# A change to a kernel

A Trainium2 kernel in raw Bass. Each change is traced through the code before it is run; then its result is given, and at the end why.

## The inputs

From the reference program:

~~~python
D_MODEL = 1024
BATCH = 1
SEQ = 1024
DEPTH = 1
D_HEAD = 64
H_SB = 8
H_DSA = 8
H_IDX = 8
D_IDX = 32
SB_W = H_SB * D_HEAD
DSA_W = H_DSA * D_HEAD
IDX_QW = H_IDX * D_IDX
IN_COLS = 3 * SB_W + 3 * DSA_W + IDX_QW + D_IDX + H_IDX + 2 * D_MODEL
D_FF = 4 * D_MODEL
N_META = 16
BLOCK_Q = 128
K_SEL_MAX = 256
ROPE_THETA = 500000.0
RMS_EPS = 1e-6
kernel_name = "hybrid_stickbreak_dsa_gated"
_drawn_inputs = setup_inputs
def setup_inputs(seed: int = 0) -> dict:
    key = jax.random.key(seed)
    ks = jax.random.split(key, 16)
    nrm = lambda k, shape, scale: jax.random.normal(k, shape, jnp.float32) * scale
    return {
        "x": nrm(ks[0], (BATCH, SEQ, D_MODEL), 1.0),
        "meta_tokens": nrm(ks[1], (N_META, D_MODEL), 1.0),
        "w_in": nrm(ks[2], (DEPTH, D_MODEL, IN_COLS), D_MODEL ** -0.5),
        "b_gate": nrm(ks[3], (DEPTH, 2 * D_MODEL), 0.1),
        "w_branch_sb": nrm(ks[4], (DEPTH, SB_W, D_MODEL), SB_W ** -0.5),
        "w_branch_dsa": nrm(ks[5], (DEPTH, DSA_W, D_MODEL), DSA_W ** -0.5),
        "w_out": nrm(ks[6], (DEPTH, D_MODEL, D_MODEL), D_MODEL ** -0.5),
        "g_mix_pre": 1.0 + nrm(ks[7], (DEPTH, D_MODEL), 0.02),
        "g_mix_post": 1.0 + nrm(ks[8], (DEPTH, D_MODEL), 0.02),
        "w_mlp_in": nrm(ks[9], (DEPTH, D_MODEL, D_FF), D_MODEL ** -0.5),
        "w_mlp_out": nrm(ks[10], (DEPTH, D_FF, D_MODEL), D_FF ** -0.5),
        "g_mlp_pre": 1.0 + nrm(ks[11], (DEPTH, D_MODEL), 0.02),
        "g_mlp_post": 1.0 + nrm(ks[12], (DEPTH, D_MODEL), 0.02),
    }
def setup_inputs(seed=0):
    import zlib
    import numpy as np
    out = dict(_drawn_inputs(seed))
    spreads = {}
    factors = {'g_mix_post': 30.502, 'g_mlp_pre': 38.498, 'g_mlp_post': 63.238}
    for name, (base, spread) in spreads.items():
        noise = np.random.default_rng([zlib.crc32(name.encode()), seed]).standard_normal(out[name].shape)
        drawn = base * np.exp(spread * noise) if base else spread * noise
        out[name] = __import__('jax').numpy.asarray(drawn.astype(out[name].dtype))
    for name, factor in factors.items():
        out[name] = (out[name] * factor).astype(out[name].dtype)
    return out
~~~

## The kernel

This version passes the check below. Parts that the changes do not touch are left out, as marked.

~~~python
import itertools
from contextlib import ExitStack
import numpy as np
import concourse.bass as bass
from concourse import mybir
F32, F32R, BF16, I32 = mybir.dt.float32, mybir.dt.float32r, mybir.dt.bfloat16, mybir.dt.int32
ALU, ACT = mybir.AluOpType, mybir.ActivationFunctionType
ds = bass.ds
P = 128
D = 1024
SEQ = 1024
META = 16
T = META + SEQ
KT = D // P
H, DH = 8, 64
# ... lines 16 to 19 left out
NB = SEQ // P
# ... lines 21 to 23 left out
KEYS = [META + P * (i + 1) for i in range(NB)]
# ... lines 25 to 33 left out
UNITS = [("iA", 0), ("iB", 0), ("iC", 0), ("rq", 0), ("rk", 0)]
UNITS += [(kind, p) for p in range(4) for kind in ("k", "q", "v")]
UNITS += [("nq", p) for p in range(3)] + [("nk", p) for p in range(3)]
UNITS += [("v", p) for p in range(4, 8)] + [("g", p) for p in range(2 * KT)]
U_STEP = 11
assert len(UNITS) == U_BRANCH
SB, DS = 0, 1
ROPED = ("iA", "rq", "rk")
THIRDS = [(0, 348), (348, 696), (696, T)]
HALVES = [(META, META + HALF), (META + HALF, T)]
CHUNK = [(u, c0, c1) for u, (kind, p) in enumerate(UNITS) for c0, c1 in (HALVES if kind in ("iB", "rq", "q", "nq", "g") else THIRDS)]
NC_ALL = len(CHUNK)
FIRST_CHUNK = [min(n for n in range(NC_ALL) if CHUNK[n][0] == u) for u in range(U_BRANCH)]
LAST_CHUNK = [max(n for n in range(NC_ALL) if CHUNK[n][0] == u) for u in range(U_BRANCH)]
NC_STEP = FIRST_CHUNK[U_STEP]
ROPE_NO = {n: k for k, n in enumerate(n for n in range(NC_ALL) if UNITS[CHUNK[n][0]][0] in ROPED)}
LO_NO = {n: k for k, n in enumerate(n for n in range(NC_ALL) if UNITS[CHUNK[n][0]][0] not in ("v", "g"))}
CPU = {"iA": LAST_CHUNK[0] + 1}
STORES = []
for n_ in range(NC_ALL):
    kind_ = UNITS[CHUNK[n_][0]][0]
    dmas_ = {"iA": 8, "iC": 4, "v": 1, "g": 1}.get(kind_, 2)
    STORES.append(dmas_ + (STORES[n_ - 2] if n_ >= 2 else 0))
def even_chunks(keys):
    n = -(-keys // HALF)
    step = -(-keys // (2 * n)) * 2
    return [(c * step, min((c + 1) * step, keys)) for c in range(n)]
ZCH = [even_chunks(keys) for keys in KEYS]
CH = [(i, c0, c1) for i in range(1, NB) for c0, c1 in ZCH[i]]
NCH = len(CH)
def groups(i):
    tiles = [(0, META, 0)] + [(c + 1, P, META + c * P) for c in range(i + 1)]
    return [tiles[g:g + 4] for g in range(0, len(tiles), 4)]
BLOCKS = (7, 0, 6, 1, 5, 2, 4, 3)
PAIRS = ((6, 7), (0, 1), (4, 5), (2, 3))
PT_A, PT_B = 17 * P, 9 * P
def pair_of(j):
    t, g, i = JOBS[j]
    return 4 * g + next(n for n, p in enumerate(PAIRS) if i in p)
def pt_at(i, slot):
    if (i, slot) in ((7, 8), (3, 4)):
        return 2 * P * slot
    return 2 * P * slot + P * (i % 2)
def pieces(g):
    h, cuts = 8 * g, []
    for n, (start, halves) in enumerate(((5, 2), (7, 1), (9, 2), (11, 1))):
        e, o = PAIRS[n]
        slots = list(range(o + 2))
        if halves == 2:
            m = (len(slots) + 1) // 2
            cuts += [(h + start, 1, 4 * g + n, slots[:m]), (h + start + 1, 0, 4 * g + n, slots[m:])]
        else:
            cuts += [(h + start, 0, 4 * g + n, slots)]
    return cuts
# ... lines 88 to 93 stand in the diff
PRODUCTS = [[[], []] for _ in range(NJ + 5)]
PRODUCT_END = {}
for g_ in range(2 * H):
    for step_, part_, k_, slots_ in pieces(g_):
        PRODUCTS[step_][part_].append((k_, slots_))
        PRODUCT_END[k_] = step_
OUT_AT = [[k_ for k_, step_ in PRODUCT_END.items() if step_ == j_] for j_ in range(NJ + 6)]
TPN, TP_BANK = {}, []
def tp_take(key, j):
    TPN[key] = len(TP_BANK)
    TP_BANK.append(min((4, 5, 6), key=lambda b: max([n for n, x in enumerate(TP_BANK) if x == b], default=-1)))
for half_ in range(2):
    tp_take(("v", 0, half_), 0)
for j_ in range(NJ + 3):
    if 2 <= j_ < NJ + 2:
        for g_ in range(len(groups(JOBS[j_ - 2][2]))):
            tp_take(("p", j_ - 2, g_), j_)
    if j_ % NB == 4 and j_ // NB + 1 < 2 * H:
        for half_ in range(2):
            tp_take(("v", j_ // NB + 1, half_), j_)
    if j_ in PAIR_AT:
        for half_ in range(2):
            tp_take(("r", PAIR_AT.index(j_), half_), j_)
R_GROUPS = sorted(n_ for key_, n_ in TPN.items() if key_[0] == "r")
SB_GROUPS = sorted(n_ for key_, n_ in TPN.items() if key_[0] == "p" and key_[1] < NJ // 2 and key_[2] < 2)
SB_NO = {n_: k_ for k_, n_ in enumerate(SB_GROUPS)}
HI_NO = [n_ - sum(r_ < n_ for r_ in R_GROUPS + SB_GROUPS) for n_ in range(len(TP_BANK))]
DVE_NO = [n_ - sum(r_ < n_ for r_ in SB_GROUPS) for n_ in range(len(TP_BANK))]
SB_LAST = [SB_NO.get(TPN["p", j_, min(1, len(groups(JOBS[j_][2])) - 1)]) for j_ in range(NJ)]
TP_PREV = [max([m_ for m_ in range(n_) if TP_BANK[m_] == b_], default=None) for n_, b_ in enumerate(TP_BANK)]
W_AT = FIRST_CHUNK[3] + 1
INDEX_AT = [[[] for _ in range(KT)] for _ in range(NC_STEP)]
slots_ = [(n_, k_) for n_ in range(FIRST_CHUNK[4], NC_STEP) for k_ in range(KT)]
for m_ in range(HI * NCH):
    n_, k_ = slots_[m_ * len(slots_) // (HI * NCH)]
    INDEX_AT[n_][k_].append(m_)
def work(j):
    keys = [KEYS[JOBS[x_][2]] if 0 <= x_ < NJ else 0 for x_ in (j, j - 2)]
    return 0.89 * keys[0] + 0.9 * keys[1] + 245 * sum(len(x_[1]) for part_ in PRODUCTS[j] for x_ in part_) + 600
def dve_work(j):
    return 3.5 * KEYS[JOBS[j - 1][2]] + 300 if j >= 1 else 0
STEPS = NJ // 2
left_ = [(n_, k_) for n_ in range(NC_STEP, NC_ALL) for k_ in range(KT)]
cost_ = lambda n: 3 * (CHUNK[n][2] - CHUNK[n][1]) * 0.4435
per_step = (sum(cost_(n_) for n_, _ in left_) + sum(work(j_) for j_ in range(STEPS))) / STEPS
FILL, due_, spent_ = [], 0.0, 0.0
for j_ in range(NJ + 5):
    parts_ = []
    for part_ in range(2):
        if j_ < STEPS:
            due_ += (per_step - work(j_)) / 2
        got_ = []
        while left_ and j_ < STEPS and (spent_ < due_ or (j_ == STEPS - 1 and part_ == 1)):
            got_.append(left_.pop(0))
# ... lines 148 to 153 left out
END_STEP = {CHUNK[n_][0]: j_ for j_ in range(NJ + 5) for part_ in ENDS[j_] for n_ in part_}
END_STEP.update({u_: -1 for u_ in range(U_STEP)})
HEAD_UNITS = [[5 + 3 * (g_ // 2) + k_ for k_ in range(3)] for g_ in range(H)]
HEAD_UNITS += [[3, 4] + list(range(17, 23)) + [23 + g_ // 2] for g_ in range(H)]
# ... lines 158 to 160 left out
SEARCH = [[max(0.0, dve_step - dve_work(j_)) / 2] * 2 if j_ < SEARCH_STEPS else [0.0, 0.0] for j_ in range(NJ + 6)]
# ... lines 162 to 164 left out
LAST_SUM = [max(3, 7, key=o_.index) for o_ in ORDER]
# ... lines 166 to 193 left out
B_STEPS = [(j_, part_) for j_ in range(RELOAD[3] + 6, NJ - 2) for part_ in range(2)]
B_FILL = [[[], []] for _ in range(NJ + 6)]
for n_ in range(4 * PARTS):
    j_, part_ = B_STEPS[n_ * len(B_STEPS) // (4 * PARTS)]
    B_FILL[j_][part_].append(divmod(n_, 4))
B_ENDS = [[[m_ for m_, h_ in part_ if h_ == 3] for part_ in parts_] for parts_ in B_FILL]
B_STARTS = [[m_ for part_ in parts_ for m_, h_ in part_ if h_ == 0] for parts_ in B_FILL]
# ... lines 201 to 219 left out
def build(nc, x, meta, w_units, b_gate, g_pre, g_post, g_mlp_pre, g_mlp_post, ident, strict, fill,
          rope_i, rope_d, out):
    with ExitStack() as ctx:
# ... lines 223 to 230 left out
        q_d, k_d = [scratch(f"q_d{t}", 2, H * DH, SEQ) for t in range(2)], [scratch(f"k_d{t}", 2, H * DH, T) for t in range(2)]
        v_d, iq_d, ik_d = scratch("v_d", 2 * H * DH, T), scratch("iq_d", 2, HI * DI, SEQ), scratch("ik_d", 2, DI, T)
        def head_rows(d, half, g):
            if g < H:
                return d[SB][half, g * DH:(g + 1) * DH, :]
            return d[DS][half].rearrange("(d h) t -> h d t", h=H)[g - H]
        g_d, o_d = scratch("g_d", 2 * D, SEQ), scratch("o_d", H, 2 * DH, SEQ)
# ... lines 238 to 402 left out
        with ExitStack() as st:
# ... lines 404 to 420 left out
            or_in, or_sum, or_hi, or_lo = sem("f_orin"), sem("f_orsum"), sem("f_orhi"), sem("f_orlo")
# ... lines 422 to 436 left out
            def o_part(k):
                return bk[7 if k < 4 * H or k % 2 == 0 else 1][:, 0:2 * P]
# ... lines 439 to 441 left out
            def sum_col(j):
                t, g, i = JOBS[j]
                return 128 + 16 * ((g - H) // 2) + 2 * i + g % 2
            block = st.enter_context(nc.Block())
            @block.sync
            def _(sp):
# ... lines 448 to 487 left out
                                     iq_d[g % 2].rearrange("(d h) t -> h d t", h=HI)[h]).then_inc(qi_in[h], 16)
                def load_head(g):
                    s = g % 2
                    if g >= 2:
                        sp.wait_ge(z_ready, Z_END[8 * (g - 1) - 1])
                        sp.wait_ge(tp_ready, TPN["v", g - 1, 1] + 1)
                    elif g == 1:
                        sp.wait_ge(tp_ready, TPN["v", 0, 1] + 1)
                        sp.wait_ge(s_ready, HI * NCH)
                    for half in range(2):
                        rows = slice(64 * half, 64 * half + 64)
                        sp.dma_start(q_st[s][rows].bitcast(F32), head_rows(q_d, half, g)).then_inc(q_in[s], 16)
                        sp.dma_start(k_hi[s][rows].bitcast(F32), head_rows(k_d, 0, g)).then_inc(q_in[s], 16)
                        sp.dma_start(k_lo[s][rows].bitcast(F32), head_rows(k_d, 1, g)).then_inc(q_in[s], 16)
                    sp.dma_start(v_raw[0:DH, :], v_d[g * DH:(g + 1) * DH, 0:T // 2 + 8]).then_inc(v_in, 16)
                    sp.dma_start(v_raw[DH:P, 0:T // 2 - 8], v_d[g * DH:(g + 1) * DH, T // 2 + 8:T]).then_inc(v_in, 16)
                def spill(k):
                    sp.wait_ge(o_free, k + 1)
                    sp.dma_start(o_d[k // 4, :, pair_cols(k)], o_st[:, k % 2]).then_inc(o_spilled[k % 2], 16)
                sp.dma_start(rp_cos[:], rope_i[0]).then_inc(tab_in, 16)
                sp.dma_start(rp_sin[:], rope_i[1]).then_inc(tab_in, 16)
                for u in range(U_STEP):
                    load_unit(sp, u + 2, u % 2)
                    if u == 1:
                        sp.wait_ge(rope_r, CPU["iA"])
                        sp.dma_start(rp_cos[:], rope_d[0]).then_inc(tab_in, 16)
                        sp.dma_start(rp_sin[:], rope_d[1]).then_inc(tab_in, 16)
                    for n in range(FIRST_CHUNK[u], LAST_CHUNK[u] + 1):
                        if n == FIRST_CHUNK[3]:
                            for v in range(3):
                                in_dram(v)
                            for g in range(4):
                                sp.dma_start(ki[32 * g:32 * g + 32].bitcast(F32), ik_d[g // 2]).then_inc(ki_in, 16)
                            load_qi(0)
                        store(n)
                        if 0 <= n - FIRST_CHUNK[3] < HI - 1:
                            load_qi(n - FIRST_CHUNK[3] + 1)
                    if u == 8:
                        for v in (5, 6, 7):
                            in_dram(v)
                        load_head(0)
                def load_gate(m):
                    u, k, c = part_at(m)
                    sp.dma_start(gate_sb[:, m % 2], g_d[k * P:(k + 1) * P, c * HALF:(c + 1) * HALF]).then_inc(gate_sb_in[m % 2], 16)
                def store_part(m):
                    u, k, c = part_at(m)
                    sp.wait_ge(part_gated, m + 1)
                    sp.dma_start(m1_d[k * P:(k + 1) * P, c * HALF:(c + 1) * HALF], m1_st[:, m % 2]).then_inc(m1_out[m % 2], 16)
                    if m + 2 < PARTS:
                        load_gate(m + 2)
                for j in range(NJ + 5):
                    for u in STARTS[j]:
                        load_unit(sp, u + 2, u % 2)
                    for m in B_STARTS[j]:
# ... lines 542 to 556 stand in the diff
                    if j % NB == 1 and j // NB + 1 < 2 * H:
                        g = j // NB + 1
                        for u in HEAD_UNITS[g]:
# ... lines 560 to 565 stand in the diff
                                sp.wait_ge(o_spilled[s], 16 * 4 * (p + 1))
                            if p == 0:
                                in_dram(U_BRANCH - 1)
                            else:
                                sp.wait_ge(or_lo, p)
                            for half in range(2):
                                for g in range(2):
                                    sp.dma_start(o_raw[half][DH * g:DH * g + DH], o_d[2 * p + g, DH * half:DH * half + DH, :]).then_inc(or_in, 16)
            @block.gpsimd
            def _(pool):
                def rest_chunk(n):
                    u = CHUNK[n][0]
                    if n in LO_NO:
                        b, w = n % 2, CHUNK[n][2] - CHUNK[n][1]
                        pool.wait_ge(hi_evac, n + 1)
                        pool.tensor_tensor(stage_lo[:, b, 0:w], stage_lo[:, b, 0:w].bitcast(F32), stage_hi[:, b, 0:w].bitcast(F32),
                                           ALU.subtract).then_inc(lo_evac, 1)
                    if n == LAST_CHUNK[u]:
                        rest_unit(pool, u + 2, u % 2)
                def rest_turned(j):
                    for k, tiles in enumerate(groups(JOBS[j][2])[:2]):
                        raw = a_buf[:, j % 3, 512 * k:512 * k + len(tiles) * P].rearrange("p (c k) -> p c k", c=len(tiles))
                        pool.wait_ge(sb_hi, SB_NO[TPN["p", j, k]] + 1)
                        pool.tensor_tensor(pt_of(pt_lo, j, tiles), raw, pt_of(pt_hi, j, tiles).bitcast(F32), ALU.subtract).then_inc(sb_lo, 1)
                for u in range(U_STEP):
                    rest_unit(pool, u + 2, u % 2)
                for j in range(STEPS + 2):
                    for n in ENDS[j][0]:
                        rest_chunk(n)
                    if j >= 2:
                        rest_turned(j - 2)
                    for n in ENDS[j][1]:
                        rest_chunk(n)
                for j in range(NJ // 2 + 1, NJ + 6):
                    for p in range(4):
                        if j == RELOAD[p] + 1:
                            pool.wait_ge(or_in, 64 * (p + 1))
                            pool.tensor_tensor(o_raw[0][:], o_raw[0][:], o_raw[1][:], ALU.add).then_inc(or_sum, 1)
                        if j == RELOAD[p] + 3:
                            pool.wait_ge(or_hi, p + 1)
                            pool.tensor_tensor(o_lo[:, p, :], o_raw[0][:], o_hi[:, p, :].bitcast(F32), ALU.subtract).then_inc(or_lo, 1)
                    for p in range(3):
                        if j == PAIR_AT[p]:
                            pool.wait_ge(op_hi, p + 1)
                            pool.tensor_tensor(o_lo[:, 4 + p, :], o_pair[p][:], o_hi[:, 4 + p, :].bitcast(F32), ALU.subtract).then_inc(op_lo, 1)
                    for m in B_ENDS[j][0] + B_ENDS[j][1] if j < NJ + 5 else []:
                        if m % 4 == 3:
                            u = part_at(m)[0]
                            rest_unit(pool, u + 2, u % 2)
            @block.tensor
            def _(pe):
                def bank_read(n):
                    kind = UNITS[CHUNK[n][0]][0]
                    if kind in ("v", "g") or n >= NC_STEP:
# ... lines 620 to 637 left out
                def branch_part(m, h):
                    u, k, c = part_at(m)
                    if h == 0:
                        if m == 0:
                            pe.wait_ge(or_lo, 4)
                            bank_read(NC_ALL - 2 + NC_ALL % 2)
                        else:
                            pe.wait_ge(part_gated, m)
                        pe.wait_ge(lo_done, u + 1)
                    for n, (w, a) in enumerate(((w_hi, o_hi), (w_hi, o_lo), (w_lo, o_hi))):
                        mm = pe.matmul(bk[0][:], w[:, u % 2, 4 * (k % 2) + h, :], a[:, h, c * HALF:(c + 1) * HALF], start=h == 0 and n == 0,
                                       stop=h == 3 and n == 2)
                    if h == 3:
                        mm.then_inc(part_mm, 1)
# ... lines 652 to 697 left out
                def turn(j):
# ... lines 699 to 701 left out
                    else:
                        pe.wait_ge(exp_done, j + 1 - NJ // 2)
                    for k, tiles in enumerate(groups(i)):
                        n = TPN["p", j, k]
                        turn_bank(n)
                        for m, (slot, r, col) in enumerate(tiles):
                            mm = pe.transpose(bk[TP_BANK[n]][0:r, m * P:(m + 1) * P], a_buf[:, j % 3, col:col + r], idf[:])
                        mm.then_inc(tp_ready, 1)
                def turn_sums(p):
                    pe.wait_ge(r_spread, p + 1)
                    for half in range(2):
                        n = TPN["r", p, half]
                        turn_bank(n)
                        for m in range(4):
                            i = 4 * half + m
                            mm = pe.transpose(bk[TP_BANK[n]][:, m * P:(m + 1) * P], r_wide[:, i * P:(i + 1) * P], idf[:])
                        mm.then_inc(tp_ready, 1)
                def product(k, slots):
                    g, (e, o) = k // 4, PAIRS[k % 4]
                    hi, lo = pt_hi[k % 2], pt_lo[k % 2]
                    first, last = slots[0] == 0, slots[-1] == o + 1
                    if first and k == 4 * H + 1:
                        bank_read(NC_ALL - 2 + (1 + NC_ALL) % 2)
                    elif first and k:
                        pe.wait_ge(o_free, k if k <= 4 * H else k - 1)
                    for slot in slots:
                        for i in (e, o):
                            if slot % 4 == 0 and slot < i + 2:
                                n = TPN["p", 8 * g + BLOCKS.index(i), slot // 4]
                                if n in SB_NO:
                                    pe.wait_ge(sb_lo, SB_NO[n] + 1)
                                else:
                                    pe.wait_ge(tp_free, DVE_NO[n] + 1)
                        r = META if slot == 0 else P
                        if slot <= e + 1:
                            dst, cols = o_part(k), slice(2 * P * slot, 2 * P * slot + 2 * P)
                        else:
                            dst, cols = o_part(k)[:, P:2 * P], slice(pt_at(o, slot), pt_at(o, slot) + P)
                        for w in (hi, lo):
                            mm = pe.matmul(dst, v_hl[0:r, g % 2, slot, :], w[0:r, cols], start=slot == 0 and w is hi,
                                           stop=slot == o + 1 and w is lo)
                    if last:
                        mm.then_inc(pv_done, 1)
                for n in range(NC_STEP):
                    for kt in range(KT):
                        project(n, kt)
                        if n == W_AT and kt == 0:
                            pe.wait_ge(hi_evac, LAST_CHUNK[2] + 1)
                            for i in range(NB):
                                mm = pe.transpose(bk[7][:, i * HI:(i + 1) * HI], w_t[:, i * P:(i + 1) * P], idf[0:HI, 0:HI])
                            mm.then_inc(wt_t, 1)
                        for m in INDEX_AT[n][kt]:
                            if m == 0:
                                pe.wait_ge(ki_in, 64)
                            index_score(m)
                pe.wait_ge(s_relu, HI * NCH)
                pe.wait_ge(z_tp, 3)
                values(0)
# ... lines 760 to 771 stand in the diff
                        values(j // NB + 1)
                    if j in PAIR_AT:
# ... lines 774 to 779 stand in the diff
                        product(k, slots)
            def value_parts(g, half, n, part):
                d, m = slice(DH * part, DH * part + DH), 5 - half
                src = bk[TP_BANK[n]][:, 0:m * DH].rearrange("p (c d) -> p c d", c=m)
                return (slice(None), g % 2, slice(5 * half, 5 * half + m), d), src
            @block.scalar
            def _(act):
                def evacuate(n):
                    u, c0, c1 = CHUNK[n]
                    kind, p = UNITS[u]
                    b, w = n % 2, c1 - c0
                    act.wait_ge(pj_done, n + 1)
                    if kind in ROPED:
                        r = ROPE_NO[n]
                        if r:
                            act.wait_ge(rope_r, r)
                        act.copy(rp_swp[0:64, 0:w], pj[b][64:P, 0:w])
                        act.copy(rp_swp[64:P, 0:w], pj[b][0:64, 0:w]).then_inc(swapped, 1)
                    if n >= 2:
                        act.wait_ge(stored[b], 16 * STORES[n - 2])
                    if kind in ROPED:
                        act.wait_ge(rope_r, ROPE_NO[n] + 1)
                        act.copy(stage_hi[:, b, 0:w], rp_t1[:, 0:w]).then_inc(hi_evac, 1)
                    elif kind == "v":
                        act.copy(stage_hi[:, b, 0:w].bitcast(F32), pj[b][:, 0:w]).then_inc(hi_evac, 1)
                    elif kind == "g":
                        act.activation(stage_hi[:, b, 0:w].bitcast(F32), pj[b][:, 0:w], ACT.Sigmoid, bias=bg[:, p:p + 1]).then_inc(hi_evac, 1)
                    else:
                        if kind == "iC":
                            m0 = max(c0, META)
                            act.copy(w_t[:, m0 - META:c1 - META], pj[b][96:96 + HI, m0 - c0:w])
                        if u >= U_STEP:
                            act.copy(stage_lo[:, b, 0:w].bitcast(F32), pj[b][:, 0:w])
                        act.copy(stage_hi[:, b, 0:w], pj[b][:, 0:w]).then_inc(hi_evac, 1)
                    if n == LAST_CHUNK[u]:
                        round_unit(act, u + 2, u % 2, (u + 2) // 2)
                def relu(m):
                    _, c0, c1 = CH[m % NCH]
                    act.wait_ge(s_ready, m + 1)
                    if m >= 4:
                        act.wait_ge(s_acc, m - 3)
                    act.activation(relu_b[:, m % 4, 0:c1 - c0], bk[2 + m % 4][:, 0:c1 - c0], ACT.Relu).then_inc(s_relu, 1)
                def sticks(j):
                    t, g, i = JOBS[j]
                    keys = KEYS[i]
                    for m, (c0, c1) in enumerate(ZCH[i]):
                        z = Z_END[j] - len(ZCH[i]) + m
                        src = bk[2 + z % 2][:, 0:c1 - c0]
                        act.wait_ge(z_ready, z + 1)
                        if m == 0 and j >= 3:
                            act.wait_ge(tp_ready, TPN["p", j - 3, len(groups(JOBS[j - 3][2])) - 1] + 1)
                            act.wait_ge(sb_lo, SB_LAST[j - 3] + 1)
                        act.activation(a_buf[:, j % 3, c0:c1], src, ACT.Sigmoid, scale=DH ** -0.5)
                        if m == 0 and j >= 2:
                            act.wait_ge(a_done, j - 1)
# ... lines 835 to 867 left out
                def output(k):
                    g = k // 4
                    act.wait_ge(pv_done, k + 1)
                    if g < H:
# ... lines 872 to 874 left out
                    else:
                        r = DH * (g % 2)
                        act.copy(o_pair[(g - H) // 2][r:r + DH, pair_cols(k)], o_part(k)[0:DH]).then_inc(top_done, 1)
# ... lines 878 to 900 left out
                for j in range(NJ + 5):
                    if j < NJ and JOBS[j][0] == SB:
# ... lines 903 to 907 left out
                    for m in B_ENDS[j][0]:
                        next_unit(m)
                    if 2 <= j < NJ + 2:
                        round_weights(j - 2)
                    if j % NB == 4 and j // NB + 1 < 2 * H:
                        round_values(j // NB + 1)
                    if j < NJ and JOBS[j][0] == DS:
# ... lines 915 to 917 left out
                    for m in B_ENDS[j][1]:
                        next_unit(m)
                    for p in range(4):
                        if j == RELOAD[p] + 3:
                            reload(p)
                    if j > NJ // 2 and j % 16 == 0:
                        spread((j - NJ // 2) // 16 - 1)
                    for k in OUT_AT[j]:
                        output(k)
                    for p in range(3):
                        if j == PAIR_AT[p]:
                            round_pair(p)
            @block.vector
            def _(dve):
# ... lines 932 to 969 left out
                def select():
# ... lines 971 to 1052 left out
                    for b in range(NB):
                        d0 = SOFF[b] + KEYS[b] - P
                        part = sc[:, d0:d0 + P] if b else mask0[:, KEYS[0] - P:KEYS[0]]
                        op(dve.tensor_tensor(part, part, fill_f[:], ALU.add))
# ... lines 1057 to 1067 left out
                def logits(j):
# ... lines 1069 to 1071 left out
                    if j - 2 < NJ // 2:
                        dve.wait_ge(a_done, j - 1)
                    else:
                        dve.wait_ge(exp_done, j - 1 - NJ // 2)
# ... lines 1076 to 1088 left out
                def scale_pair(p):
                    if p < 3:
                        dve.wait_ge(o_free, 4 * H + 8 * (p + 1))
                    else:
                        dve.wait_ge(or_lo, 4)
                    for half in range(2):
                        n = TPN["r", p, half]
                        src, cols = bk[TP_BANK[n]][:], slice(half * HALF, (half + 1) * HALF)
                        dve.wait_ge(tp_ready, n + 1)
                        if p < 3:
                            dve.tensor_tensor(o_pair[p][:, cols], o_pair[p][:, cols], src, ALU.mult).then_inc(tp_free, 1)
                        else:
                            dve.wait_ge(m1_out[half], 16 * KT)
                            dve.tensor_copy(r_last[:, cols], src).then_inc(tp_free, 1)
                def rest_weights(j):
                    t, g, i = JOBS[j]
                    for k, tiles in enumerate(groups(i)):
                        n, m = TPN["p", j, k], len(tiles)
                        if n in SB_NO:
                            continue
                        dve.wait_ge(tp_hi, HI_NO[n] + 1)
                        dve.tensor_tensor(pt_of(pt_lo, j, tiles), bk[TP_BANK[n]][:, 0:m * P].rearrange("p (c k) -> p c k", c=m), pt_of(pt_hi, j, tiles).bitcast(F32),
                                          ALU.subtract).then_inc(tp_free, 1)
                def rest_values(g):
                    for half in range(2):
                        n = TPN["v", g, half]
                        dve.wait_ge(tp_hi, HI_NO[n] + 1)
                        dst, src = value_parts(g, half, n, 1)
                        dve.tensor_tensor(v_hl[dst], src, v_hl[value_parts(g, half, n, 0)[0]].bitcast(F32), ALU.subtract).then_inc(tp_free, 1)
                def gate_part(m):
                    dve.wait_ge(gate_sb_in[m % 2], 16 * (m // 2 + 1))
                    if m >= 2:
                        dve.wait_ge(m1_out[m % 2], 16 * (m // 2))
                    dve.wait_ge(part_mm, m + 1)
                    dve.tensor_tensor(m1_st[:, m % 2], bk[0][:], gate_sb[:, m % 2], ALU.mult).then_inc(part_gated, 1)
                def add_bottom(k):
                    g, r = k // 4, DH * (k // 4 % 2)
                    dst = o_pair[(g - H) // 2][r:r + DH, pair_cols(k)]
                    dve.wait_ge(top_done, k + 1 - 4 * H)
                    dve.tensor_tensor(dst, dst, o_part(k)[DH:P], ALU.add).then_inc(o_free, 1)
                for n in range(NC_STEP):
                    for kt in range(KT):
                        if n == W_AT and kt == 0:
                            dve.wait_ge(wt_t, 1)
                            dve.tensor_copy(w_tok[:], bk[7][:, 0:NB * HI]).then_inc(wt_done, 1)
                            dve.wait_ge(wt_done, 1)
                        for m in INDEX_AT[n][kt]:
                            accumulate(m)
                    rest(n)
                dve.wait_ge(s_relu, HI * NCH)
                for q in range(3):
                    dve.memset(bk[4 + q][:], 0.0).then_inc(z_tp, 1)
                for q in range(2):
                    dve.memset(n_buf[:, q, T:T + 1], 1.0).then_inc(n_one, 1)
                dve.wait_ge(n_one, 2)
                rest_values(0)
                search, spent, due = select(), 0.0, 0.0
                for j in range(NJ + 6):
                    if 1 <= j < NJ + 1 and JOBS[j - 1][0] == SB:
                        stick(j - 1)
                    if j > NJ // 2 and j % 16 == 0:
                        reciprocals((j - NJ // 2) // 16 - 1)
                    if j < NJ and JOBS[j][0] == DS:
                        logits(j)
                    if j < NJ + 5:
                        for n in ENDS[j][0]:
                            rest(n)
                        for m in B_ENDS[j][0]:
                            gate_part(m)
                    due += SEARCH[j][0]
                    while spent < due:
                        spent += next(search, 1e9)
                    if 2 <= j < NJ + 2:
                        rest_weights(j - 2)
# ... lines 1163 to 1172 stand in the diff
                        for m in B_ENDS[j][1]:
                            gate_part(m)
                    due += SEARCH[j][1]
                    while spent < due:
                        spent += next(search, 1e9)
        gate = at("gate", [P, 2, 2, SEQ], F32, O_BACK)
        gated = at("gated", [P, 2, 2, SEQ], F32, O_BACK + 16384)
        m_hi = at("m_hi", [P, KT, SEQ], F32R, O_RB)
        m_lo = at("m_lo", [P, KT, SEQ], F32R, O_RB + KT * SEQ * 4)
        O_TOP = O_RB + 2 * KT * SEQ * 4
        f_d = scratch("f_d", FF // 2, 7, P, HALF)
        raw3 = at("raw3", [P, D], F32, O_TOP)
        raw_ring = [raw3[:]] + [w_raw[:, s].rearrange("p k n -> p (k n)") for s in (U_OUT % 2, (U_OUT + 1) % 2)]
        ring_in = [sem(f"t_raw{r}") for r in range(3)]
        V0 = U_OUT + 2
        def load_ring(sp, v):
            sp.wait_ge(lo_done, v - 2)
            r = (v - V0) % 3
            sp.dma_start(raw_ring[r], w_units[v * P:(v + 1) * P, :]).then_inc(ring_in[r], 16)
        def wide(name, off):
            return at(name, [P, D], F32R, off)
        row_hi = [w_hi[:, (U_OUT + k) % 2].rearrange("p k n -> p (k n)") for k in range(2)]
        row_lo = [w_lo[:, (U_OUT + k) % 2].rearrange("p k n -> p (k n)") for k in range(2)]
        row_hi += [wide(f"row_hi{k}", O_XA + (k - 2) * 8192)[:] for k in range(2, KT)]
        row_lo += [wide(f"row_lo{k}", O_XA + (k - 2) * 8192 + 4096)[:] for k in range(2, KT)]
        O_SLOTS, O_MH, O_ML = O_XA + 49152, O_RB, O_RB + KT * SEQ * 4
        HT = KT // 2
        gb = at("gb", [P, 2, D], F32, O_SEL)
        rr, nn = at("rr", [P, 2, D], F32, O_BACK), at("nn", [P, 2, D], F32, O_BACK + 8192)
        t2_raw, t3_raw = (at(n, [P, HT, HALF], F32, O_BACK + 16384 + 8192 * i) for i, n in enumerate(("t2_raw", "t3_raw")))
        m_raw = at("m_raw", [P, KT, SEQ], F32, O_ML)
        t_hi = [at(f"t_hi{i}", [P, HT, HALF], F32R, O_XA + 16384 * i) for i in range(3)]
        t_lo = [at(f"t_lo{i}", [P, HT, HALF], F32R, O_XA + 16384 * i + 8192) for i in range(3)]
        junk_m = at("junk_m", [P, D], F32, O_SLOTS + 12288)
        slot_at = [O_SLOTS, O_SLOTS + 4096, O_SLOTS + 8192, O_W + 8192, O_W + 12288, O_SLOTS + 12288]
        s_hi = [at(f"s_hi{r}", [P, HT, P], F32R, o) for r, o in enumerate(slot_at)]
        s_lo = [at(f"s_lo{r}", [P, HT, P], F32R, o + 2048) for r, o in enumerate(slot_at)]
        unit_at = [O_W, O_W + 4096, O_TOP, O_TOP + 4096, O_BACK + 4096, O_BACK + 8192]
        u_raw = [at(f"u_raw{r}", [P, KT, P], F32, o) for r, o in enumerate(unit_at)]
        s13 = [at(f"s13_{x}", [P, HT, P], F32, O_W + 20480 + 2048 * x) for x in range(2)]
        s24 = [at(f"s24_{x}", [P, HT, P], F32, O_SEL + 4096 + 2048 * x) for x in range(2)]
        def pair_of_tiles(name, off):
            return [at(f"{name}{x}", [P, HALF], F32, off + 2048 * x) for x in range(2)]
        c11, c22 = pair_of_tiles("c11_", O_W + 16384), pair_of_tiles("c22_", O_SEL)
        c12, c21 = pair_of_tiles("c12_", O_BACK), pair_of_tiles("c21_", O_BACK + 20480)
        f_s1, f_s2 = pair_of_tiles("f_s1_", O_BACK + 12288), pair_of_tiles("f_s2_", O_BACK + 24576)
        f_s3, f_s4 = pair_of_tiles("f_s3_", O_BACK + 28672), pair_of_tiles("f_s4_", O_BACK + 16384)
        QP = 4
        f_raw = [at(f"f_raw{r}", [P, QP, HALF], F32, O_ML + 16384 * r) for r in range(2)]
        f_hi = [at(f"f_hi{r}", [P, QP, HALF], F32R, O_XA + 16384 * r) for r in range(2)]
        f_lo = [at(f"f_lo{r}", [P, QP, HALF], F32R, O_XA + 16384 * r + 8192) for r in range(2)]
        v_hi = [at(f"v_hi{r}", [P, QP, HALF], F32R, O_MH + 16384 * r) for r in range(2)]
        v_lo = [at(f"v_lo{r}", [P, QP, HALF], F32R, O_MH + 16384 * r + 8192) for r in range(2)]
        b_raw = {n: at(f"b{n}", [P, QP, HALF], F32, o) for n, o in ((11, O_ML + 8192), (12, O_W), (22, O_TOP), (21, O_BACK + 16384))}
        t13 = at("t13", [P, QP, HALF], F32, O_ML + 24576)
        t24 = at("t24", [P, QP, HALF], F32, O_SEL)
        acc = at("acc", [P, NB, D], F32, O_XA + 32768)
        fin = {4 + n: at(f"fin{n}", [P, D], F32, (O_ML + 8192 + 4096 * n) if n < 2 else O_W + 4096 * (n - 2)) for n in range(4)}
# ... lines 1231 to 1233 left out
        with ExitStack() as st:
# ... lines 1235 to 1248 left out
            w_sum, s_hi_done, s_lo_done, product, copied, added = (sem("m_" + n) for n in ("wsum", "shi", "slo", "prod", "copy", "add"))
# ... lines 1250 to 1280 left out
            def _(sp):
# ... lines 1282 to 1327 left out
                def load_b(n, c):
                    row = (U_MLP + FF + 8 * c) * P
                    part = w_units[row:row + 8 * P, :].rearrange("(q two p) n -> two p q n", two=2, p=P)[n // 10 - 1]
                    sp.dma_start(b_raw[n][:], part[:, :, (n % 10 - 1) * HALF:(n % 10) * HALF]).then_inc(b_in[n], 16)
# ... lines 1332 to 1339 left out
                for g in range(GROUPS):
# ... lines 1341 to 1357 left out
                    else:
                        sp.wait_ge(product, USE[5, b] + 1)
# ... lines 1360 to 1373 left out
                    if g + 1 == GROUPS:
                        sp.wait_ge(product, USE[3, b] + 1)
# ... lines 1376 to 1386 left out
                sp.wait_ge(product, N1)
# ... lines 1388 to 1456 left out
            def _(pe):
# ... lines 1458 to 1495 left out
                def inner(k):
# ... lines 1497 to 1538 left out
                    mm.then_inc(product, 1)
# ... lines 1540 to 1581 left out
            def _(act):
# ... lines 1583 to 1586 left out
                def round_first(k):
# ... lines 1588 to 1593 left out
                    if k >= RING:
                        act.wait_ge(product, k - RING + 1)
# ... lines 1596 to 1598 left out
                def round_second(i, h):
# ... lines 1600 to 1602 left out
                    else:
                        act.wait_ge(product, USE[3 if i else 5, FF // 2 - 1] + 1)
# ... lines 1605 to 1683 left out
                def inner_out(k):
                    p, j = FIRST[k]
                    g, x = j // 2, j % 2
                    act.wait_ge(product, k + 1)
# ... lines 1688 to 1749 left out
            def _(dve):
# ... lines 1751 to 1868 left out
                def inner_add(k):
# ... lines 1870 to 1872 left out
                    dve.wait_ge(product, k + 1)
# ... lines 1874 to 1903 left out
                def t_sums(i):
# ... lines 1905 to 1915 left out
                    if free in SECOND:
                        dve.wait_ge(vl, 2 * (SECOND.index(free) + 1))
                    elif p == 5:
                        dve.wait_ge(product, USE[3, FF // 2 - 1] + 1)
# ... lines 1920 to 2011 left out
def kernel(x, meta_tokens, w_in, b_gate, w_branch_sb, w_branch_dsa, w_out, g_mix_pre, g_mix_post,
# ... lines 2013 to 2032 left out
    units += [cols([(H * d + h, c + DH * h + d) for h in range(H) for d in range(16)]) for c in (1536, 2048)]
    for p in range(4):
        units += [unit(w_in, c + P * p) for c in (512, 0, 1024)]
    units += [cols([(H * d + h, c + DH * h + 16 + 16 * n + d) for h in range(H) for d in range(16)]) for c in (1536, 2048) for n in range(3)]
# ... lines 2037 to 2051 left out
    freq_d = np.repeat(np.arange(8), H)
# ... lines 2053 to 2068 left out
~~~

## The check

Each version is built for the chip and then run in the instruction-level simulator with its race detector on. The run must end, and the outputs must be finite and agree with the reference within bounds. A version can fail by a data race, a semaphore race, a deadlock, NaN or inf, wrong values, a read of memory that it has not written, or a refusal by the build. The simulator fills memory that was never written with NaN and refuses most reads of bytes that still belong to an earlier tile.

## Change 1, to the kernel above

~~~diff
--- before.py
+++ after.py
@@ -88,6 +88,7 @@
 JOBS = [(t, H * t + h, i) for t in (SB, DS) for h in range(H) for i in BLOCKS]
 NJ = len(JOBS)
 Z_END = list(itertools.accumulate(len(ZCH[i]) for _, _, i in JOBS))
+SECOND_HALF = NJ // 2 + 2
 NZ_SB = Z_END[NJ // 2 - 1]
 RELOAD = [NJ // 2 + 6 + 4 * p_ for p_ in range(4)]
 PAIR_AT = [NJ // 2 + 16 * (p_ + 1) + 4 for p_ in range(3)] + [NJ + 1]
@@ -542,15 +543,9 @@
                         if m % 4 == 0:
                             u = part_at(m)[0]
                             load_unit(sp, u + 2, u % 2)
-                    if j == RELOAD[3] + 4:
-                        sp.wait_ge(or_lo, 4)
-                        load_gate(0)
-                        load_gate(1)
                     for part in range(2):
                         for n in ENDS[j][part]:
                             store(n)
-                        for m in B_ENDS[j][part]:
-                            store_part(m)
                     for k in OUT_AT[j]:
                         if k < 4 * H:
                             spill(k)
@@ -560,6 +555,12 @@
                             assert END_STEP[u] < j, (u, END_STEP[u], j)
                             in_dram(u)
                         load_head(g)
+                    for m in B_ENDS[j - 1][0] + B_ENDS[j - 1][1] if j else []:
+                        store_part(m)
+                    if j == RELOAD[3] + 4:
+                        sp.wait_ge(or_lo, 4)
+                        load_gate(0)
+                        load_gate(1)
                     for p in range(4):
                         if j == RELOAD[p]:
                             for s in range(2):
@@ -760,12 +761,11 @@
                 for j in range(NJ + 5):
                     if j < NJ:
                         scores(j)
-                    for k, slots in PRODUCTS[j][0]:
-                        product(k, slots)
+                    if j < SECOND_HALF:
+                        for k, slots in PRODUCTS[j][0]:
+                            product(k, slots)
                     for n, kt in FILL[j][0]:
                         project(n, kt)
-                    for m, h in B_FILL[j][0]:
-                        branch_part(m, h)
                     if 2 <= j < NJ + 2:
                         turn(j - 2)
                     if j % NB == 4 and j // NB + 1 < 2 * H:
@@ -774,6 +774,11 @@
                         turn_sums(PAIR_AT.index(j))
                     for n, kt in FILL[j][1]:
                         project(n, kt)
+                    for m, h in B_FILL[j][0]:
+                        branch_part(m, h)
+                    if j >= SECOND_HALF:
+                        for k, slots in PRODUCTS[j][0]:
+                            product(k, slots)
                     for m, h in B_FILL[j][1]:
                         branch_part(m, h)
                     for k, slots in PRODUCTS[j][1]:
@@ -1163,10 +1168,11 @@
                     for k in (OUT_AT[j - 1] if j else ()):
                         if k >= 4 * H:
                             add_bottom(k)
-                    if j % NB == 4 and j // NB + 1 < 2 * H:
-                        rest_values(j // NB + 1)
-                    if j in PAIR_AT:
-                        scale_pair(PAIR_AT.index(j))
+                    late = 0
+                    if (j - late) % NB == 4 and (j - late) // NB + 1 < 2 * H:
+                        rest_values((j - late) // NB + 1)
+                    if j - late in PAIR_AT:
+                        scale_pair(PAIR_AT.index(j - late))
                     if j < NJ + 5:
                         for n in ENDS[j][1]:
                             rest(n)
~~~

### Trace

**Step 1. Diff by hunk.**
- Tables: adds the integer `SECOND_HALF = NJ // 2 + 2`.
- Sync queue, first part: removes the first `load_gate` pair and `store_part` from before `spill`. Touches `gate_sb`, `m1_st`, `m1_d`, `part_gated`, `m1_out`.
- Sync queue, second part: puts `store_part` (for `B_ENDS[j - 1]`) and the `load_gate` pair after `load_head`.
- Tensor queue, first part: part-0 products are conditional on `j < SECOND_HALF`, and part-0 `branch_part` is removed from before `turn`.
- Tensor queue, second part: `B_FILL[j][0]` and second-half products now follow `turn`, `values`, `turn_sums` and `FILL[j][1]`. Touches bank 0 (branch), banks 1 and 7 (products), `part_mm`, `pv_done`.
- Vector queue: `late = 0` in the index of `rest_values` and `scale_pair`.

**Step 2. Constants.** `JOBS` has 2·8·8 entries, so NJ = 128 and `SECOND_HALF` = 66. `RELOAD` = 70, 74, 78, 82. `PAIR_AT` = 84, 100, 116, 129. The name is defined after NJ and used later, so it resolves.

**Step 3. Sync hunk.** At j = 0 the `if j else []` avoids index -1. `B_STEPS` covers steps 88 to 125, so the last `store_part` runs at 126, inside `range(NJ + 5)`. The `load_gate` pair goes at j = 86, before any gated part. Its `or_lo` wait of 4 needs the subtraction that GpSimd places at step 85. A part gated at step j is stored at j + 1, where its own `part_gated` wait still guards it, and `load_gate(m + 2)` follows that wait. The later order costs time only: with parts spaced two or more steps apart, the loads for m + 2 are issued before step-order need.

**Step 4. Vector hunk.** With `late = 0`, every expression equals the old one. Nothing changes on that queue, so its order inside a step is still: `logits(j)`, `gate_part(m)` for `B_ENDS[j][0]`, `rest_weights(j - 2)`, `add_bottom`, `rest_values`, `scale_pair`, `gate_part` for part 1.

**Step 5. Products moved after `turn`.** Question: does `values` at step 8g+4 overwrite `v_hl` still needed by a product moved later? `pieces(g)` uses starts 5, 7, 9, 11, so head g-1 ends at 8(g-1)+11 = 8g+3, and head g starts at 8g+5. No product stands in step 8g+4 at all. At step 129 the entry is `(start + h, 1, ...)` with 120 + 9, which is part 1 and not moved. The move of products therefore never crosses `values` or `turn_sums`, only `turn`. At j = 66 the order changes only within that step, so no product is issued twice or skipped.

**Step 6. Branch parts: which steps hold an end in part 0?** `B_STEPS` has 38·2 = 76 slots. `PARTS` itself is defined in lines left out. The wait `m1_out[half]` at `16 * KT` means 8 stores per parity, which points to PARTS = 16, so 64 pieces. Piece n goes to slot n·76//64. Ends are n = 4m + 3:
- m = 0: n = 3, slot 3, step 89 part 1.
- m = 1: n = 7, 532//64 = 8, step 88 + 4 = 92, part 0.
- m = 7: n = 31, slot 36, step 106 part 0.
- m = 15: n = 63, slot 74, step 125 part 0.

Thus `B_ENDS[92][0]` is [1]. Had PARTS been 32, piece n = 15 would fall in slot 15·76//128 = 8, the same step and part, so the finding does not hang on that number.

**Step 7. Step 92 on the tensor queue.** 92 % 8 = 4 and 92//8 + 1 = 12 < 16, so `values(12)` runs here. The order now is `scores(92)`, `turn(90)`, `values(12)`, then `branch_part(1, 3)`, whose `mm.then_inc(part_mm, 1)` raises `part_mm` to 2. Before the change that increment preceded `turn(90)`.

**Step 8. Transpose banks at step 92.** `tp_take` picks the least recently used of banks 4, 5, 6, which cycles with period three. JOBS[90] has 90 % 8 = 2, so block `BLOCKS[2]` = 6, with 8 tiles and 2 groups. The takes at step 92 are, in order: ("p",90,0) = n, ("p",90,1) = n+1, ("v",12,0) = n+2, ("v",12,1) = n+3. Group n+3 shares its bank with n, so `TP_PREV[n+3]` = n. Step 92 is not in `PAIR_AT`.

The bodies of `turn_bank` and `values` are left out. `TP_PREV` and `turn_bank(n)` in the printed `turn` and `turn_sums` show its purpose: hold a bank's next transpose until the previous group is read. The transposed group n is last read by the vector subtraction in `rest_weights(90)`, which increments `tp_free`; job 90 is in the second half, so `SB_NO` does not contain it.

**Step 9. Step 92 on the vector queue.** Question: can `rest_weights(90)` run before `part_mm` reaches 2? `gate_part(1)` stands ahead of it in the same queue and does `dve.wait_ge(part_mm, m + 1)`, that is 2. The Trainium skill gives VectorE a strict FIFO queue, so the subtraction cannot overtake. The loop is:
- VectorE holds at `gate_part(1)` until `branch_part(1, 3)` completes.
- TensorE's `branch_part(1, 3)` stands behind `values(12)` half 1. The skill page on TensorE says matmuls start in program order and only weight loads are pulled ahead.
- `values(12)` half 1 needs bank n freed by `rest_weights(90)`, which stands behind `gate_part(1)`.

No other engine supplies `part_mm` or frees that group, so nothing breaks the cycle.

**Step 10. Could earlier steps fail?** Steps before 88 have no branch piece. At 89 the end is in part 1, whose `gate_part` stands after `rest_weights`, so it closes. Steps 88, 90 and 91 hold no part-0 end. At step 84 `values` and `turn_sums` meet no gate. Product moves from 66 on wait on `sb_lo` or `tp_free` of earlier turns and, at a product's first slot, on `o_free` from earlier outputs (`bank_read` for k = 33), with nothing new on the vector side waiting in front of them. No unordered access shows in the printed moves.

**Step 11. Weighing.** The cycle at step 92 holds on every schedule, given that `turn_bank` guards bank reuse, as the passing kernel needs. Were that guard absent the result would be a race, but its absence is unlikely. The forecast is a hang at step 92, with tensor and vector queues waiting on each other.

Verdict before the run: it deadlocks (chance of passing: 4 in 100).

### Result

The version deadlocked.

~~~text
DeadlockException: Deadlock detected!
simulate(): machine quiescent with 32 timeline(s) still parked — deadlock:
  core 0 I-10099: parked on SemWait { wait: SyncWait { sync_type: semaphore, id: 164, ant_name: Some("f_tp"), wait_mode: sem_ge_imm, wait_value: Some(188), wait_reg: None }, receive_overhead_ns: 8 }
  core 0 I-12050: parked on SemWait { wait: SyncWait { sync_type: semaphore, id: 183, ant_name: Some("f_pmm"), wait_mode: sem_ge_imm, wait_value: Some(2), wait_reg: None }, receive_overhead_ns: 7 }
  core 0 I-1225: parked on SemWait { wait: SyncWait { sync_type: semaphore, id: 184, ant_name: Some("f_pgated"), wait_mode: sem_ge_imm, wait_value: Some(2), wait_reg: None }, receive_overhead_ns: 0 }
  core 0 I-1722: parked on SemWait { wait: SyncWait { sync_type: semaphore, id: 104, ant_name: Some("hi_done"), wait_mode: sem_ge_imm, wait_value: Some(46), wait_reg: None }, receive_overhead_ns: 35 }
[cut]
~~~

## Trying a fix

Step 9 found it: `f_pmm` 2 is `gate_part(1)`, `f_pgated` 2 is `store_part(1)`; `f_tp` 188 is group 187, `values(12)` half 1. Part-0 gating must follow `scale_pair`; ScalarE's `next_unit`, likely waiting on branch work, moves behind `round_values` too. The message is cut.

~~~diff
--- before.py
+++ after.py
@@ -911,6 +911,4 @@
                     for n in ENDS[j][0]:
                         evacuate(n)
-                    for m in B_ENDS[j][0]:
-                        next_unit(m)
                     if 2 <= j < NJ + 2:
                         round_weights(j - 2)
@@ -921,5 +919,5 @@
                     for n in ENDS[j][1]:
                         evacuate(n)
-                    for m in B_ENDS[j][1]:
+                    for m in B_ENDS[j][0] + B_ENDS[j][1]:
                         next_unit(m)
                     for p in range(4):
@@ -1159,6 +1157,4 @@
                         for n in ENDS[j][0]:
                             rest(n)
-                        for m in B_ENDS[j][0]:
-                            gate_part(m)
                     due += SEARCH[j][0]
                     while spent < due:
@@ -1177,5 +1173,5 @@
                         for n in ENDS[j][1]:
                             rest(n)
-                        for m in B_ENDS[j][1]:
+                        for m in B_ENDS[j][0] + B_ENDS[j][1]:
                             gate_part(m)
                     due += SEARCH[j][1]
~~~

At step 92 `rest_weights(90)` now frees group 184 before VectorE waits for `part_mm` 2, so `values(12)` and then `branch_part(1, 3)` can run. Each part keeps its order and its waits. A part ending in part 0 may be followed by the next part's start in part 1, but that waits only on work already issued ahead. The main risk is an unprinted wait in `next_unit` or `round_weights`, which seems small. Chance of passing: 87 in 100.

The patched version passed the check.

The run passed with both hunks in place; by the printed queues it is the VectorE move that cures the fault. The patched version was not run on a chip. "Part-0 gating must follow `scale_pair`" asks too much: step 92 has no `scale_pair`, and following `rest_weights(90)` would break this loop. The ScalarE hunk guesses at the left-out `next_unit`, was not tested alone, and adds order not shown to be needed. Early part-0 gating is given up; the change's own moves stay.

## Why change 1 failed

The rule is a circular wait between in-order queues: a consumer may not stand ahead of work that the instructions in front of its producer need. It comes from the code, from the skill pages' VectorE FIFO and in-order matmuls, and from the parked semaphores. Before the change, part-0 `branch_part` stood before `turn(j - 2)` and `values`, which agreed with `gate_part` standing before `rest_weights`. A chip would hang too (not run).

The trace in hindsight. The forecast was right, by the true cause; steps 7 to 9 decided it. One clause is false: step 5 says that the moved products cross only `turn`. From step 88 on they also go behind the `branch_part` pieces of part 0 (at step 90, behind `branch_part(1, 0)`, piece 4 in slot 4). The patched version keeps that order, so the verdict does not hang on it.

Step 8 relied on the left-out `turn_bank` and `values` bodies, and step 6 inferred PARTS = 16 from a wait. The parked values 188 and 2 fit both: with 32 parts, part 1 would end at step 90 instead. TensorE's own wait is not among the parked lines shown. The patched version keeps the product and store moves of steps 3 and 5, so the simulator raises no objection to those.

To carry over. When a producer is moved later on one in-order queue, check whether its consumer on another queue now stands before work, such as freeing a rotating PSUM bank, that the instructions now ahead of the producer need.
